# A change to a kernel

A Trainium2 kernel in Tile. Each change is traced through the code before it is run; then its result is given, and at the end why.

## The inputs

From the reference program:

~~~python
D_MODEL = 1024
BATCH = 1
SEQ = 1024
DEPTH = 1
MEM_LEN = 256
HEAD_DIM = 128
ATTN_HEADS = 6
ATTN_KV_HEADS = 2
ATTN_GROUP = ATTN_HEADS // ATTN_KV_HEADS
WINDOW = 128
BLOCK = 128
ROPE_DIM = HEAD_DIM // 4
ROPE_THETA = 500000.0
LRU_WIDTH = 768
LRU_BLOCKS = 6
LRU_BLOCK_W = LRU_WIDTH // LRU_BLOCKS
CONV_WIDTH = 4
CONV_LEFT = CONV_WIDTH // 2
LRU_C = 8.0
MEM_HEADS = 4
N_BRANCH = 3
PEER_HEADS = 8
PEER_KEYS = 128
PEER_EXPERTS = PEER_KEYS * PEER_KEYS
PEER_QDIM = 256
PEER_HALF = PEER_QDIM // 2
PEER_TOPK = 16
PEER_CHUNK = 128
EPS = 1e-6
NEG_INF = -1e30
ATTN_Q_W = ATTN_HEADS * HEAD_DIM
ATTN_KV_W = ATTN_KV_HEADS * HEAD_DIM
MEM_Q_W = MEM_HEADS * HEAD_DIM
GATE_W = N_BRANCH * D_MODEL
IN_W = ATTN_Q_W + 2 * ATTN_KV_W + 2 * LRU_WIDTH + MEM_Q_W + GATE_W
kernel_name = "hybrid_swa_rglru_mem_peer_encoder"
~~~

The reference program's inputs, by name, type and shape:

~~~text
x: float32 [1, 1024, 1024]
mem: float32 [1, 256, 1024]
positions: int32 [1, 1024]
g_mix: float32 [1, 1024]
g_mem: float32 [1, 1024]
w_in: float32 [1, 1024, 6400]
gate_b: float32 [1, 3072]
attn_sink: float32 [1, 6]
conv_w: float32 [1, 4, 768]
conv_b: float32 [1, 768]
lru_wr: float32 [1, 2, 6, 128, 128]
lru_br: float32 [1, 2, 768]
lru_wi: float32 [1, 2, 6, 128, 128]
lru_bi: float32 [1, 2, 768]
lru_lambda: float32 [1, 2, 768]
w_mem_kv: float32 [1, 1024, 1024]
p_attn: float32 [1, 768, 1024]
p_lru: float32 [1, 768, 1024]
p_mem: float32 [1, 512, 1024]
w_out: float32 [1, 1024, 1024]
g_ffn: float32 [1, 1024]
w_peer_q: float32 [1, 1024, 2048]
peer_sub_keys: float32 [1, 8, 2, 128, 128]
peer_u: float32 [1, 16384, 1024]
peer_v: float32 [1, 16384, 1024]
g_final: float32 [1024]
~~~

## The kernel

This version passes the check below. Parts that the changes do not touch are left out, as marked.

~~~python
from contextlib import ExitStack
import numpy as np
import concourse.bass as bass
import concourse.tile as tile
from concourse import mybir
from concourse._compat import with_exitstack
F32 = mybir.dt.float32
F32R = mybir.dt.float32r
BF = mybir.dt.bfloat16
I32 = mybir.dt.int32
U32 = mybir.dt.uint32
AF = mybir.ActivationFunctionType
OP = mybir.AluOpType
AX = mybir.AxisListType
PSUM = bass.MemoryType.PSUM
DRAM = bass.MemoryType.DRAM
T = 1024
D = 1024
DC = D // 128
NT = T // 128
M = 256
HD = 128
SCALE = HD ** -0.5
NEG = -1e30
EPS = 1e-6
NE = 16384
GROUPS = ["ddd", "gdd", "gg"]
BUDS = [((0.0,0.0,0.0),0), ((7.0,5.0,3.0),0), ((8.0,5.0,3.0),1)]
EARLY = 0
FIN = (2, 1)
PTV = (1,)
PTM = (1,)
GEND = 127
OJ = 2
UBE = 4
AOI = 1
GDC = 3.0
HSIDE = ("right", "left", "left")
LROWS = 4
HP = 3000
PB = (3, 2, 3)
PBA = (2, 3, 3)
PBM = (3, 1, 4)
RH = 2
BIG = 1.5 * 2.0 ** 23
RC = 0.5
RBUD = 2.0
WB = {"w_raw": 2, "w_hi": 3, "w_lo": 3}
WQ = {"w_raw": 1, "w_hi": 3, "w_lo": 3}
NHELD = 4
WAITG = 20.0
NS = 2
GS = 1
LO_E, LO_A, LO_B, LO_U, LO_V = "V", "PV", "P", "V", "V"
INP, DIR = False, False
UB = 6
RB = 2
VB = 6
SB = 2
GQ = 4
TG = 32
CQ, CK, CV, CX, CL, CM, CG = 0, 6, 8, 10, 16, 22, 26
BOUND = []
LENS = []
_p = 0
for _a in range(16):
    if _a:
        BOUND.append(_p)
    LENS.append(16 // (_a + 1))
    _p += 16 // (_a + 1)
NCAND = _p
@with_exitstack
def encoder_layer(ctx, tc, x, mem, pos, g_mix, g_mem, w_in, gate_b, sink, conv_w, conv_b, lru_wr, lru_br,
# ... lines 74 to 76 left out
    tiles = "".join(GROUPS)
    assert len(tiles) == NT
    ND = tiles.count("d")
    mkes = ExitStack()
    consts = mkes.enter_context(tc.tile_pool(name="consts", bufs=1, side="left"))
    small = ctx.enter_context(tc.tile_pool(name="small", bufs=4, side="right"))
    pes = ExitStack()
    pmm = ptr = pss = None
    def psum_banks(*bufs):
        nonlocal pmm, ptr, pss
        pes.close()
        pmm, ptr, pss = [pes.enter_context(tc.tile_pool(name=name, bufs=n, space=PSUM, reuse_waits="tile"))
                         for name, n in zip(("pmm", "ptr", "pss"), bufs)]
    psum_banks(*PB)
    dram = ctx.enter_context(tc.tile_pool(name="dram", bufs=1, space=DRAM))
    dense_tiles = [t for t in range(NT) if tiles[t] == "d"]
    br_d = dram.tile([16, 128, T], F32, name="br_d")
    xn_d = dram.tile([NT, 128, D], F32, name="xn_d")
    h2_d = dram.tile([NT, 128, D], F32, name="h2_d")
    ht_d = dram.tile([2, 128, DC, T], F32, name="ht_d")
    wl_d = dram.tile([6 * DC + DC + 16, 128, DC, 128], F32, name="wl_d")
    NTG = ND * 128 // TG
    if ND:
        g_d = dram.tile([NTG, 128, 128, TG], F32, name="g_d")
    gs_d = [dram.tile([128, 128, 128], F32, name=f"gs_d{k}") for k in range(NS)]
    def const(name, shape, src, dt=F32, eng=None):
        t = consts.tile(shape, dt, name=name)
        (eng or nc.sync).dma_start(t, src)
        return t
    jp = consts.tile([128, 128], I32, name="jp")
    nc.gpsimd.iota(jp, pattern=[[1, 128]], base=0, channel_multiplier=-1)
    ident = consts.tile([128, 128], F32, name="ident")
    nc.vector.tensor_scalar(ident, jp, 0.0, None, op0=OP.is_equal)
    iota_f = consts.tile([128, 128], F32, name="iota_f")
    nc.gpsimd.iota(iota_f, pattern=[[1, 128]], base=0, channel_multiplier=0, allow_small_or_imprecise_dtypes=True)
    tok_f = consts.tile([128, 1], F32, name="tok_f")
    nc.gpsimd.iota(tok_f, pattern=[[0, 1]], base=0, channel_multiplier=1, allow_small_or_imprecise_dtypes=True)
    gmix = const("gmix", [128, DC], g_mix)
    gmem = const("gmem", [128, DC], g_mem)
    gffn = const("gffn", [128, DC], g_ffn_c)
    rx = consts.tile([128, NT], F32, name="rx")
    def rsqrt(v, n, pool, y=None):
        if y is None:
            y = pool.tile([128, n], F32, name="rs_y")
        t = pool.tile([128, n], F32, name="rs_t")
        nc.vector.tensor_scalar(y.bitcast(I32), v.bitcast(I32), -0.5, 1597463007.0, op0=OP.mult, op1=OP.add)
        for _ in range(3):
            nc.vector.tensor_mul(t, y, y)
            nc.vector.scalar_tensor_tensor(t, t, -0.5, v, op0=OP.mult, op1=OP.mult)
            nc.vector.scalar_tensor_tensor(y, t, 1.5, y, op0=OP.add, op1=OP.mult)
        return y
    def rms(xts, junks, pool=None, to=None):
        pool = pool or small
        n = len(xts)
        v = pool.tile([128, n], F32, name="vv")
        for k in range(n):
            nc.scalar.activation(junks[k], xts[k], AF.Square, accum_out=v[:, k:k + 1])
        nc.vector.tensor_scalar(v, v, 1.0 / D, EPS, op0=OP.mult, op1=OP.add)
        return rsqrt(v, n, pool, to)
    def mm3(ps, terms, first=True, last=True):
        n = len(terms)
        for k, (lh, ll, rh, rl) in enumerate(terms):
            s = first and k == 0
            e = last and k == n - 1
            nc.tensor.matmul(ps, lh, rh, start=s, stop=False)
            nc.tensor.matmul(ps, lh, rl, start=False, stop=False)
            nc.tensor.matmul(ps, ll, rh, start=False, stop=e)
    turn = {}
    wpools = []
    def split(hi, lo, raw, engines):
        nc.scalar.activation(hi, raw, AF.Copy)
        k = turn[engines] = turn.get(engines, -1) + 1
        eng = nc.gpsimd if engines[k % len(engines)] == "P" else nc.vector
        eng.tensor_sub(lo, raw, hi)
    def ring(name, shape, dt):
        k = turn[name] = (turn.get(name, -1) + 1) % sum(n[name] for _, n in wpools)
        for pool, n in wpools:
            if k < n[name]:
                return pool.tile(shape, dt, name=name, bufs=n[name])
            k -= n[name]
    def load_w(src, engines, nc_=DC, key=None, again=False):
        his, los = [], []
        for hi, lo, n in load_halves(src, engines, nc_, key, again):
            his += [hi[:, c] for c in range(n)]
            los += [lo[:, c] for c in range(n)]
        return his, los
    def load_halves(src, engines, nc_=DC, key=None, again=False):
# ... lines 164 to 166 left out
        for a in range(0, nc_, 4):
            b = min(nc_, a + 4)
            hi = ring("w_hi", [128, 4, 128], F32R)
            lo = ring("w_lo", [128, 4, 128], F32R)
            if again:
                nc.scalar.activation(hi[:, :b - a], raw[:, a:b], AF.Copy)
                nc.sync.dma_start(lo[:, :b - a].bitcast(F32), wl_d[key, :, a:b])
            else:
                split(hi[:, :b - a], lo[:, :b - a], raw[:, a:b], engines)
                if key is not None:
                    nc.sync.dma_start(wl_d[key, :, a:b], lo[:, :b - a].bitcast(F32))
            out.append((hi, lo, b - a))
        return out
    def load_w256(wide, src0, src1, engines):
        hi = wide.tile([128, DC, 256], F32R, name="wv_hi", bufs=1)
        lo = wide.tile([128, DC, 256], F32R, name="wv_lo", bufs=1)
        for k, src in enumerate((src0, src1)):
            raw = ring("w_raw", [128, DC, 128], F32)
            nc.sync.dma_start(raw, src)
            split(hi[:, :, k * 128:(k + 1) * 128], lo[:, :, k * 128:(k + 1) * 128], raw, engines)
        return hi, lo
    def transposed(xs, gcol, hi, lo):
        n = len(xs)
        for dc in range(DC):
            p = ptr.tile([128, n, 128], F32, name="tr")
            for k in range(n):
                nc.tensor.transpose(p[:, k], xs[k][:, dc * 128:(dc + 1) * 128], ident)
            pv = p.rearrange("p a b -> p (a b)")
            nc.scalar.activation(hi[:, dc], pv, AF.Copy, scale=gcol[:, dc:dc + 1])
            nc.vector.scalar_tensor_tensor(lo[:, dc], pv, gcol[:, dc:dc + 1], hi[:, dc], op0=OP.mult,
                                           op1=OP.subtract)
    def normed(pool, srcs, to=None, have=None):
        n = len(srcs)
        xt = [pool.tile([128, D], F32, name="xin", bufs=n) for _ in srcs]
        xs = [pool.tile([128, D], F32, name="xs", bufs=n) for _ in srcs]
        for k in range(n):
            nc.sync.dma_start(xt[k], srcs[k])
        r = have if have is not None else rms(xt, xs, to=to)
        for k in range(n):
            nc.vector.tensor_scalar(xs[k], xt[k], r[:, k:k + 1], None, op0=OP.mult)
        return xs
    wp = mkes.enter_context(tc.tile_pool(name="wp", bufs=2, side="left"))
    wpools[:] = [(wp, WB)]
    with ExitStack() as pa:
        ahs = ExitStack()
        ah = ahs.enter_context(tc.tile_pool(name="ah", bufs=1, side="right", reuse_waits="tile"))
        h_hi = ah.tile([128, DC, T], F32R, name="h_hi")
        h_lo = ah.tile([128, DC, T], F32R, name="h_lo")
        def proj(src, evac, wide=2):
            hi, lo = load_w(src, LO_E)
            for nh in range(2):
                ps = pmm.tile([128, 512], F32, name="mm")
                sl = slice(nh * 512, (nh + 1) * 512)
                mm3(ps, [(hi[dc], lo[dc], h_hi[:, dc, sl], h_lo[:, dc, sl]) for dc in range(DC)])
                evac(ps, sl)
        mk = pa.enter_context(tc.tile_pool(name="memkv", bufs=1, side="left", reuse_waits="tile"))
        km = mk.tile([128, 4, M], F32, name="km")
        vm = mk.tile([128, 2, 512], F32, name="vm")
        with tc.tile_pool(name="memx", bufs=1, side="left", reuse_waits="tile") as mp, \
                tc.tile_pool(name="xa", bufs=1, side="left", reuse_waits="tile") as xa:
            m_hi = mp.tile([128, DC, M], F32R, name="m_hi")
            m_lo = mp.tile([128, DC, M], F32R, name="m_lo")
            def tokens(half):
                xs = normed(xa, [x[(half * 4 + k) * 128:(half * 4 + k + 1) * 128] for k in range(4)],
                            to=rx[:, half * 4:half * 4 + 4])
                hs_ = slice(half * 512, (half + 1) * 512)
                transposed(xs, gmix, h_hi[:, :, hs_], h_lo[:, :, hs_])
                nc.sync.dma_start(ht_d[0, :, :, hs_], h_hi[:, :, hs_].bitcast(F32))
                nc.sync.dma_start(ht_d[1, :, :, hs_], h_lo[:, :, hs_].bitcast(F32))
            def mem_k(h):
                hi, lo = load_w(w_mem[h], LO_E)
                ps = pmm.tile([128, M], F32, name="mm")
                mm3(ps, [(hi[dc], lo[dc], m_hi[:, dc], m_lo[:, dc]) for dc in range(DC)])
                nc.scalar.activation(km[:, h], ps, AF.Copy)
            def mem_v(q):
                hi, lo = load_w256(mp, w_mem[4 + 2 * q], w_mem[5 + 2 * q], LO_E)
                for mb in range(2):
                    ps = pmm.tile([128, 256], F32, name="mm")
                    sl = slice(mb * 128, (mb + 1) * 128)
                    mm3(ps, [(m_hi[:, dc, sl], m_lo[:, dc, sl], hi[:, dc], lo[:, dc]) for dc in range(DC)])
                    nc.scalar.activation(vm[:, mb, q * 256:(q + 1) * 256], ps, AF.Copy)
            xs = normed(mp, [mem[k * 128:(k + 1) * 128] for k in range(2)])
            transposed(xs, gmem, m_hi, m_lo)
            tokens(0)
# ... lines 251 to 255 left out
        aq = pa.enter_context(tc.tile_pool(name="aq", bufs=1, side="left", reuse_waits="tile"))
        qT = aq.tile([128, 8, T], F32, name="qT")
        vt = aq.tile([128, NT, 256], F32, name="vt")
        with tc.tile_pool(name="lru", bufs=1, side="left", reuse_waits="tile") as lp, \
                tc.tile_pool(name="lruc", bufs=1, side="left", reuse_waits="tile") as lc:
            wr = lc.tile([128, 2, 6, 128], F32, name="wr")
            nc.sync.dma_start(wr, lru_wr)
            wi = lc.tile([128, 2, 6, 128], F32, name="wi")
            nc.sync.dma_start(wi, lru_wi)
            cw = lc.tile([128, 6, 4], F32, name="cw")
            nc.sync.dma_start(cw, conv_w)
            cb = lc.tile([128, 6], F32, name="cb")
            nc.sync.dma_start(cb, conv_b)
            rb = lc.tile([128, 3, 12], F32, name="rb")
# ... lines 270 to 272 left out
            hb = lc.tile([128, 2, 12], F32, name="hb")
            nc.vector.tensor_scalar(hb, rb[:, 0:2], 0.5, None, op0=OP.mult)
            sp = lc.tile([128, 6, 12], F32, name="sp")
# ... lines 276 to 291 left out
            def conv(b):
                xp = lp.tile([128, T + 3], F32, name="xp")
                nc.gpsimd.memset(xp[:, 0:2], 0.0)
                nc.gpsimd.memset(xp[:, T + 2:T + 3], 0.0)
                proj(w_in[CX + b], lambda ps, sl: nc.scalar.activation(xp[:, sl.start + 2:sl.stop + 2], ps, AF.Copy))
                xc = lp.tile([128, T], F32, name="xc", bufs=2)
                nc.scalar.activation(xc, xp[:, 0:T], AF.Identity, scale=cw[:, b, 0:1], bias=cb[:, b:b + 1])
                for j in range(1, 4):
                    nc.vector.scalar_tensor_tensor(xc, xp[:, j:j + T], cw[:, b, j:j + 1], xc, op0=OP.mult, op1=OP.add)
                return xc
            def gelu_gate(b):
                gl = lp.tile([128, T], F32, name="gl", bufs=2)
                proj(w_in[CL + b], lambda ps, sl: nc.scalar.activation(gl[:, sl], ps, AF.Gelu_apprx_tanh))
                return gl
            def recur(b, xc, gl):
                hs = []
                dirs = []
                for d in range(2):
                    c = d * 6 + b
                    tr = lp.tile([128, T], F32, name="l_r", bufs=2)
                    ti = lp.tile([128, T], F32, name="l_i", bufs=2)
                    for wt, dst, k in ((wr, tr, 0), (wi, ti, 1)):
                        for nh in range(2):
                            ps = pss.tile([128, 512], F32, name="ss")
                            sl = slice(nh * 512, (nh + 1) * 512)
                            nc.tensor.matmul(ps, wt[:, d, b], xc[:, sl], start=True, stop=True)
                            nc.scalar.activation(dst[:, sl], ps, AF.Tanh, scale=0.5, bias=hb[:, k, c:c + 1])
                    th = lp.tile([128, T], F32, name="l_t", bufs=2)
                    nc.scalar.activation(th, tr, AF.Tanh, scale=sp2[:, c:c + 1], bias=sp2[:, c:c + 1])
                    nc.scalar.activation(tr, tr, AF.Exp, scale=sp4n[:, c:c + 1], bias=sp4n[:, c:c + 1])
                    dirs.append((tr, ti, th))
                for d in range(2):
                    tr, ti, th = dirs[d]
                    aa = lp.tile([128, T], F32, name="l_a", bufs=2)
                    nc.vector.tensor_scalar(tr, tr, 0.5, 0.5, op0=OP.mult, op1=OP.add)
                    nc.vector.scalar_tensor_tensor(aa, th, 1.0, tr, op0=OP.add, op1=OP.mult)
                    nc.scalar.activation(th, th, AF.Sqrt)
                    nc.vector.scalar_tensor_tensor(tr, aa, 2.0, tr, op0=OP.subtract, op1=OP.mult)
                    nc.vector.tensor_scalar(aa, tr, -2.0, -1.0, op0=OP.mult, op1=OP.add)
                    nc.vector.scalar_tensor_tensor(ti, ti, 1.0, xc, op0=OP.add, op1=OP.mult)
                    nc.vector.tensor_mul(th, th, tr)
                    nc.vector.tensor_mul(ti, ti, th)
                    if d == 0:
                        nc.vector.tensor_tensor_scan(tr, aa, ti, 0.0, op0=OP.mult, op1=OP.add)
                    else:
                        nc.vector.tensor_tensor_scan(tr[:, ::-1], aa[:, ::-1], ti[:, ::-1], 0.0, op0=OP.mult, op1=OP.add)
                    hs.append(tr)
                nc.vector.tensor_add(hs[0], hs[0], hs[1])
                nc.vector.scalar_tensor_tensor(gl, hs[0], -1.0, gl, op0=OP.mult, op1=OP.mult)
                nc.sync.dma_start(br_d[6 + b], gl)
            xc = conv(0)
            for b in range(6):
                gl = gelu_gate(b)
                after = conv(b + 1) if b < 5 else None
                recur(b, xc, gl)
                xc = after
        with tc.tile_pool(name="rope", bufs=1, side="left", reuse_waits="tile") as rp:
            zero = rp.tile([128, 512], F32, name="zero")
            nc.vector.memset(zero, 0.0)
            for k in range(NS):
                for q in range(8):
                    nc.gpsimd.dma_start(gs_d[k][:, q * 16:q * 16 + 16, :].rearrange("j (a b) t -> j a (b t)", a=4),
                                        zero[:, None, :].to_broadcast([128, 4, 512]))
            pi = rp.tile([32, T], I32, name="pi")
            nc.sync.dma_start(pi, pos.to_broadcast([32, T]))
            cosT = rp.tile([32, T], F32, name="cosT")
            sinT = rp.tile([32, T], F32, name="sinT")
            ang = rp.tile([32, T], F32, name="ang")
            fr = rp.tile([32, 2], F32, name="fr")
            nc.sync.dma_start(fr[:, 0:1], inv_freq)
            nc.sync.dma_start(fr[:, 1:2], sgn)
            nc.vector.tensor_copy(ang, pi)
            nc.vector.tensor_scalar(ang, ang, fr[:, 0:1], None, op0=OP.mult)
            n1 = rp.tile([32, T], F32, name="n1")
            n2 = rp.tile([32, T], F32, name="n2")
            nc.vector.tensor_scalar(n1, ang, float(np.float32(1 / (2 * np.pi))), None, op0=OP.mult)
            big = 1.5 * 2.0 ** 23
            nc.vector.tensor_scalar(n1, n1, big, None, op0=OP.add)
            nc.vector.tensor_scalar(n1, n1, -big, None, op0=OP.add)
            nc.vector.tensor_scalar(n2, n1, big * 4096, None, op0=OP.add)
            nc.vector.tensor_scalar(n2, n2, -big * 4096, None, op0=OP.add)
            nc.vector.tensor_sub(n1, n1, n2)
            rest = 2 * np.pi
            for k in range(3):
                if k < 2:
# ... lines 377 to 380 left out
                rest -= cpart
                for nn in (n2, n1):
                    nc.vector.scalar_tensor_tensor(ang, nn, -cpart, ang, op0=OP.mult, op1=OP.add)
            pif = float(np.float32(3.1415925))
            nc.vector.tensor_scalar(ang, ang, pif, -pif, op0=OP.min, op1=OP.max)
            nc.scalar.activation(sinT, ang, AF.Sin)
            nc.vector.tensor_scalar(sinT, sinT, fr[:, 1:2], None, op0=OP.mult)
            nc.scalar.activation(ang, ang, AF.Abs)
            nc.vector.tensor_scalar(ang, ang, -1.0, float(np.float32(np.pi / 2)), op0=OP.mult, op1=OP.add)
            nc.scalar.activation(cosT, ang, AF.Sin)
            for h in (6, 7, 0, 1, 2, 3, 4, 5):
                def ev(ps, sl, h=h):
                    nc.scalar.activation(qT[:, h, sl], ps, AF.Copy)
                proj(w_in[CQ + h], ev)
                rot = rp.tile([32, T], F32, name="rot", bufs=2)
                nc.sync.dma_start(rot[0:16], qT[16:32, h])
                nc.sync.dma_start(rot[16:32], qT[0:16, h])
                nc.vector.tensor_mul(rot, rot, sinT)
                nc.vector.tensor_mul(qT[0:32, h], qT[0:32, h], cosT)
                nc.vector.tensor_add(qT[0:32, h], qT[0:32, h], rot)
            hi, lo = load_w256(rp, w_in[CV], w_in[CV + 1], LO_E)
            for t in range(NT):
                ps = pmm.tile([128, 256], F32, name="mm")
                sl = slice(t * 128, (t + 1) * 128)
                mm3(ps, [(h_hi[:, dc, sl], h_lo[:, dc, sl], hi[:, dc], lo[:, dc]) for dc in range(DC)])
                nc.scalar.activation(vt[:, t], ps, AF.Copy)
        mp = pa.enter_context(tc.tile_pool(name="mema", bufs=1, side="left", reuse_waits="tile"))
        qm = mp.tile([128, 4, T], F32, name="qm")
        for h in range(4):
            proj(w_in[CM + h], lambda ps, sl, h=h: nc.scalar.activation(qm[:, h, sl], ps, AF.Copy))
        ahs.close()
        keep = ctx.enter_context(tc.tile_pool(name="keep", bufs=1, side="right", reuse_waits="tile"))
        psum_banks(*PBA)
        gbv = keep.tile([128, 24], F32, name="gbv")
        nc.sync.dma_start(gbv, gate_b)
        nc.vector.tensor_scalar(gbv, gbv, 0.5, None, op0=OP.mult)
        bnd = keep.tile([128, 2, 256], BF, name="bnd")
        lens = keep.tile([128, 8, 15], F32, name="lens")
        nc.sync.dma_start(lens.rearrange("p a b -> p (a b)"), len_row.to_broadcast([128, 120]))
        def memory_block(n):
            qs = slice(n * 128, (n + 1) * 128)
            sm = mp.tile([128, 4, M], F32, name="sm", bufs=2)
            st = small.tile([128, 3, 4], F32, name="stm")
            for hh in range(2):
                ps = pss.tile([128, 2, M], F32, name="ss")
                for k in range(2):
                    nc.tensor.matmul(ps[:, k], qm[:, 2 * hh + k, qs], km[:, 2 * hh + k], start=True, stop=True)
                nc.vector.tensor_reduce(out=st[:, 0, 2 * hh:2 * hh + 2], in_=ps, axis=AX.X, op=OP.max)
                nc.vector.tensor_scalar(st[:, 0, 2 * hh:2 * hh + 2], st[:, 0, 2 * hh:2 * hh + 2], -SCALE, None, op0=OP.mult)
                for k in range(2):
                    h = 2 * hh + k
                    nc.scalar.activation(sm[:, h], ps[:, k], AF.Exp, scale=SCALE, bias=st[:, 0, h:h + 1],
                                         accum_out=st[:, 1, h:h + 1])
# ... lines 434 to 436 left out
            po = pmm.tile([128, 4, 128], F32, name="mm")
            pts = []
            for mb in range(2):
                p = ptr.tile([128, 4, 128], F32, name="tr")
                for h in range(4):
                    nc.tensor.transpose(p[:, h], sm[:, h, mb * 128:(mb + 1) * 128], ident)
                pt = mp.tile([128, 4, 128], F32, name="ptm", bufs=4)
                if mb in PTM:
                    nc.vector.tensor_copy(pt, p)
                else:
                    nc.scalar.activation(pt, p, AF.Copy)
                pts.append(pt)
            for h in range(4):
                for mb in range(2):
                    nc.tensor.matmul(po[:, h], vm[:, mb, h * 128:(h + 1) * 128], pts[mb][:, h], start=(mb == 0),
                                     stop=(mb == 1))
            ob = mp.tile([128, 4, 128], F32, name="obm", bufs=2)
            nc.vector.tensor_copy(ob, po)
            nc.sync.dma_start(br_d[12:16, :, qs].rearrange("c p t -> p c t"), ob)
        with tc.tile_pool(name="att", bufs=2, side="left", reuse_waits="tile") as ap:
            maskb = ap.tile([128, 384], F32, name="maskb", bufs=1)
# ... lines 458 to 460 left out
            snk = ap.tile([128, 6], F32, name="snk", bufs=1)
            nc.sync.dma_start(snk, sink.to_broadcast([128, 6]))
            bndf = ap.tile([128, 512], F32, name="bndf", bufs=1)
            nc.sync.dma_start(bndf, bounds.to_broadcast([128, 512]))
            nc.vector.tensor_copy(bnd.rearrange("p a b -> p (a b)"), bndf)
            for n in range(NT):
                b0, b1 = max(0, n - 1), min(NT, n + 2)
                W = (b1 - b0) * 128
                off = (b0 - (n - 1)) * 128
                qs = slice(n * 128, (n + 1) * 128)
                for kv in range(2):
                    sp_ = ap.tile([128, 3, 384], F32, name="sp_", bufs=3)
                    for g in range(3):
                        ps = pss.tile([128, 384], F32, name="ss")
                        nc.tensor.matmul(ps[:, :W], qT[:, kv * 3 + g, qs], qT[:, 6 + kv, b0 * 128:b1 * 128],
                                         start=True, stop=True)
                        nc.vector.tensor_add(sp_[:, g, :W], ps[:, :W], maskb[:, off:off + W])
                    st = small.tile([128, 5, 3], F32, name="st")
# ... lines 479 to 491 left out
                    po = pmm.tile([128, 384], F32, name="mm")
                    for s in range(b1 - b0):
                        p = ptr.tile([128, 3, 128], F32, name="tr")
                        for g in range(3):
                            nc.tensor.transpose(p[:, g], sp_[:, g, s * 128:(s + 1) * 128], ident)
                        pt = ap.tile([128, 384], F32, name="pt", bufs=3)
                        if s in PTV:
                            nc.vector.tensor_copy(pt, p.rearrange("p a b -> p (a b)"))
                        else:
                            nc.scalar.activation(pt, p.rearrange("p a b -> p (a b)"), AF.Copy)
                        nc.tensor.matmul(po, vt[:, b0 + s, kv * 128:(kv + 1) * 128], pt, start=(s == 0),
                                         stop=(s == b1 - b0 - 1))
                    ob = ap.tile([128, 3, 128], F32, name="ob")
                    nc.vector.tensor_copy(ob.rearrange("p a b -> p (a b)"), po)
                    nc.sync.dma_start(br_d[kv * 3:kv * 3 + 3, :, qs].rearrange("c p t -> p c t"), ob)
                memory_block(n)
    psum_banks(*PBM)
    mk = mkes.enter_context(tc.tile_pool(name="mk", bufs=1, side="left", reuse_waits="tile"))
    rt = ctx.enter_context(tc.tile_pool(name="rt", bufs=1, side="right", reuse_waits="tile"))
# ... lines 511 to 513 left out
    def pump(budget, rows=0):
        credits[0] += budget
        while credits[0] > 0 and background:
            cost = next(background[0], None)
            if cost is None:
                background.pop(0)
            else:
                credits[0] -= cost
        if not background:
            credits[0] = 0.0
        gathers.run(min(rows, EARLY - gathers.done))
    def top_keys(rt, v1, ix, sc):
        s2 = rt.tile([128, 128], F32, name="s2", bufs=2)
        nc.vector.max(out=v1[:, 0:8], in_=sc)
        nc.vector.max_index(ix[:, 0:8], v1[:, 0:8], sc)
        nc.vector.match_replace(out=s2, in_to_replace=v1[:, 0:8], in_values=sc, imm_value=-3e38)
        nc.vector.max(out=v1[:, 8:16], in_=s2)
        nc.vector.max_index(ix[:, 8:16], v1[:, 8:16], s2)
    def routing(rt, t, v1, ix):
        ixf = rt.tile([128, 8, 2, 16], BF, name="ixf")
# ... lines 534 to 536 left out
        cand = rt.tile([128, 8, NCAND], F32, name="cand")
        o = 0
        for a in range(8):
            n = LENS[a]
            nc.vector.tensor_add(cand[:, :, o:o + n], vv[:, :, 0, a:a + 1].to_broadcast([128, 8, n]), vv[:, :, 1, 0:n])
            yield 0.25
            o += n
        nc.vector.tensor_add(cand[:, :, o:o + 8], vv[:, :, 0, 8:16], vv[:, :, 1, 0:1].to_broadcast([128, 8, 8]))
        yield 0.25
        bv = rt.tile([128, 8, 16], F32, name="bv")
        bp = rt.tile([128, 8, 16], U32, name="bp")
        for h in range(8):
            c2 = rt.tile([128, NCAND], F32, name="c2", bufs=2)
# ... lines 550 to 559 left out
        bpf = rt.tile([128, 8, 16], BF, name="bpf")
# ... lines 561 to 563 left out
        sel = (mk if own else rt).tile([128, 2, 128], F32, name=f"sel{t}" if own else "sel")
        gate = (keep if tiles[t] == "g" else mk).tile([128, 128], F32, name=f"gate{t}")
        gt = gate.rearrange("p (a b) -> p a b", a=8)
        nc.vector.tensor_sub(gt, bv, bv[:, :, 0:1].to_broadcast([128, 8, 16]))
        yield 0.25
        pk = rt.tile([128, 8, 15], F32, name="pk")
# ... lines 570 to 575 left out
        st = rt.tile([128, 8, 16], F32, name="stt")
        stb = rt.tile([128, 8, 16], BF, name="stb")
        for h0 in range(0, 8, RH):
            hs = slice(h0, h0 + RH)
            ge = rt.tile([128, RH, 16, 16], BF, name="ge")[:, :, 0:15]
            nc.vector.tensor_tensor(ge, bpf[:, hs, None, :].to_broadcast([128, RH, 15, 16]),
                                    bnd[:, 0, 0:240].rearrange("p (a b) -> p a b", a=15)[:, None].to_broadcast([128, RH, 15, 16]),
                                    op=OP.is_ge)
            yield RC / 2
            gx = rt.tile([128, RH, 16, 16], F32, name="gx")[:, :, 0:15]
            nc.vector.tensor_mul(gx, ge, pk[:, hs, :, None].to_broadcast([128, RH, 15, 16]))
            yield RC
            nc.vector.tensor_reduce(out=st[:, hs], in_=gx.rearrange("p a b c -> p a c b"), axis=AX.X, op=OP.add)
            yield RC
        nc.vector.scalar_tensor_tensor(st, ixf[:, :, 0, 0:1].to_broadcast([128, 8, 16]), 64.0, st, op0=OP.mult, op1=OP.add)
        yield 0.2
        nc.vector.tensor_scalar(fi, st, 1.0 / 64, 0.4921875, op0=OP.mult, op1=OP.subtract)
# ... lines 593 to 602 left out
        for h0 in range(0, 8, RH):
            hs = slice(h0, h0 + RH)
            ge = rt.tile([128, RH, 16, 16], BF, name="ge")
            nc.vector.tensor_tensor(ge, stb[:, hs, None, :].to_broadcast([128, RH, 16, 16]),
                                    bnd[:, 1].rearrange("p (a b) -> p a b", a=16)[:, None].to_broadcast([128, RH, 16, 16]),
                                    op=OP.is_equal)
            yield RC / 2
            nc.vector.tensor_mul(ge, ge, ixf[:, hs, 1, :][:, :, :, None].to_broadcast([128, RH, 16, 16]))
            yield RC
            nc.vector.tensor_reduce(out=fj[:, hs], in_=ge.rearrange("p a b c -> p a c b"), axis=AX.X, op=OP.add)
            yield RC
        sm = rt.tile([128, 2, 8], F32, name="gsm")
# ... lines 615 to 617 left out
        yield 0.25
        nc.vector.tensor_mul(gt, gt, sm[:, 1][:, :, None].to_broadcast([128, 8, 16]))
        yield 0.25
        if tiles[t] == "g":
            idx = keep.tile([128, 128], I32, name=f"idx{t}")
# ... lines 623 to 625 left out
        elif dense_tiles.index(t) < NS:
            idx = mk.tile([128, 128], I32, name=f"idx{t}")
# ... lines 628 to 634 left out
    def after(ins, other):
        tc.add_manual_dep(ins, other.name, mybir.DependencyInfo(mybir.DependencyClass.Sync, mybir.DependencyReason.DATA),
                          reason="scattered gates")
    def scatter_gates(t, d):
        idx, gate = route[t]
        flat = gs_d[d].rearrange("j i (t o) -> (j i t) o", o=1)
        before = []
        for h in range(8):
            now = []
            for q in range(h * 16, h * 16 + 16):
# ... lines 645 to 649 left out
                for other in before:
                    after(ins, other)
                now.append(ins)
            before = now
            yield 0.2
        landed[d] = before
    def merge_group(gi, t0, n):
        N = n * 128
        tok = slice(t0 * 128, t0 * 128 + N)
        BUD, ROWS = BUDS[gi]
        def pool(name, bufs=1):
            return tc.tile_pool(name=name, bufs=bufs, side="left", reuse_waits="tile")
        with pool("wq") as wq, pool("mgm") as mm_, ExitStack() as hps:
            wpools[:] = [(wp, WB), (wq, WQ)]
            turn.update(w_raw=-1, w_hi=-1, w_lo=-1)
            mg = mm_.tile([128, DC, N], F32, name="mg")
            hp = hps.enter_context(tc.tile_pool(name="hp", bufs=1, side=HSIDE[gi], reuse_waits="tile"))
            hh = hp.tile([128, DC, N], F32R, name="hh")
            hl = hp.tile([128, DC, N], F32R, name="hl")
            with tc.high_priority(offset=HP):
                for dc in range(0, DC, 2):
                    nc.sync.dma_start(hh[:, dc:dc + 2].bitcast(F32), ht_d[0, :, dc:dc + 2, tok])
                    nc.sync.dma_start(hl[:, dc:dc + 2].bitcast(F32), ht_d[1, :, dc:dc + 2, tok])
            with pool("mg1") as s1:
                for br, c0, ncx in ((1, 6, 6), (0, 0, 6), (2, 12, 4)):
                    bts = []
                    for c in range(ncx):
                        raw = s1.tile([128, N], F32, name="b_raw", bufs=2)
                        nc.sync.dma_start(raw, br_d[c0 + c, :, tok])
                        bt = s1.tile([128, 2, N], F32R, name="b_hl", bufs=7)
                        split(bt[:, 0], bt[:, 1], raw, LO_E)
                        bts.append(bt)
                    for f in range(DC):
                        hi, lo = load_w(w_in[CG + br * 8 + f], LO_B, DC, br * 8 + f, gi > 0)
                        pg = pmm.tile([128, N], F32, name="mm")
                        mm3(pg, [(hi[dc], lo[dc], hh[:, dc], hl[:, dc]) for dc in range(DC)])
                        sg = s1.tile([128, N], F32, name="sg", bufs=2)
# ... lines 687 to 689 left out
                        pp = pmm.tile([128, N], F32, name="mm")
# ... lines 691 to 698 left out
            with pool("mg2") as s2:
                xn = s2.tile([128, n, D], F32, name="xn")
                for k in range(n):
                    nc.sync.dma_start(xn[:, k], x[(t0 + k) * 128:(t0 + k + 1) * 128])
                with pool("mgh") as sh:
                    mh = sh.tile([128, DC, N], F32R, name="mh")
                    ml = sh.tile([128, DC, N], F32R, name="ml")
# ... lines 706 to 709 left out
                    pos = [pl.tile([128, 512], F32, name="mm" if q < 3 else "ss") for q, pl in enumerate(pls)]
# ... lines 711 to 722 left out
                hp = hps.enter_context(tc.tile_pool(name="hp", bufs=1, side="right", reuse_waits="tile"))
                hh = hp.tile([128, DC, N], F32R, name="hh")
                hl = hp.tile([128, DC, N], F32R, name="hl")
                with pool("mgx") as sx:
                    xss = [sx.tile([128, D], F32, name="xs", bufs=n) for k in range(n)]
                    r = rms([xn[:, k] for k in range(n)], xss)
                    if "g" in GROUPS[gi]:
                        grb = sx.tile([128, D], F32, name="grb")
# ... lines 731 to 745 left out
            with tc.tile_pool(name="mg3", bufs=1, side="right", reuse_waits="tile") as s3:
                v1 = [rt.tile([128, 16, 16], F32, name="v1", bufs=4) for k in range(n)]
                ix = [rt.tile([128, 16, 16], U32, name="ix", bufs=4) for k in range(n)]
                for f in range(16):
                    hi, lo = load_w(w_pq[f], LO_B, DC, 56 + f, gi > 0)
                    ps = pmm.tile([128, N], F32, name="mm")
                    mm3(ps, [(hi[dc], lo[dc], hh[:, dc], hl[:, dc]) for dc in range(DC)])
                    qp = s3.tile([128, N], F32, name="qp", bufs=2)
                    nc.scalar.activation(qp, ps, AF.Copy)
                    skt = s3.tile([128, 128], F32, name="skt", bufs=3)
                    nc.sync.dma_start(skt, subk[:, f])
                    p = pss.tile([128, n, 128], F32, name="ss")
                    for k in range(n):
                        nc.tensor.matmul(p[:, k], qp[:, k * 128:(k + 1) * 128], skt, start=True, stop=True)
                    sc = s3.tile([128, n, 128], F32, name="sc", bufs=3)
# ... lines 761 to 769 left out
    class Gathers:
        def __init__(self, ts):
            self.steps = [(t, ph, q) for t in ts for ph in range(2) for q in range(128)]
            self.issued = self.done = 0
            self.g_final = self.ending = None
            self.u, self.st = {}, {}
            self.ring, self.pos = [None] * UBE, 0
        def buffer(self):
            pool = self.ring[self.pos % len(self.ring)]
            self.pos += 1
            if pool is None:
                return gath.tile([128, D], F32, name="u", bufs=UBE)
            return pool.tile([128, D], F32, name="ux", bufs=UB - UBE)
        def widen(self, pool):
            self.ring, self.pos = [pool] * (UB - UBE) + [None] * UBE, 0
        def issue(self):
# ... lines 786 to 788 left out
            if t not in self.st:
                idx = route[t][0]
                h2 = gath.tile([128, D], F32, name="h2g", bufs=1)
                nc.sync.dma_start(h2, h2_d[t])
                ac = gath.tile([128, 128], F32, name="ac")
# ... lines 794 to 799 left out
        def op(self):
# ... lines 801 to 805 left out
            if ph == 0:
                nc.vector.tensor_tensor_reduce(out=u, in0=u, in1=h2, scale=1.0, scalar=0.0, op0=OP.mult,
                                               op1=OP.add, accum_out=ac[:, q:q + 1])
                if q == 8:
                    acc = self.st[t][3] = gath.tile([128, D], F32, name="accg", bufs=1)
# ... lines 811 to 825 left out
        def finish(self, t, acc, junk):
            v = gath.tile([128, 1], F32, name="vv")
            nc.scalar.activation(junk, acc, AF.Square, accum_out=v)
            for _ in range(FIN[0]):
                yield
            nc.vector.tensor_scalar(v, v, 1.0 / D, EPS, op0=OP.mult, op1=OP.add)
            r = rsqrt(v, 1, gath)
            for _ in range(FIN[1]):
                yield
            nc.vector.scalar_tensor_tensor(acc, acc, r, self.g_final, op0=OP.mult, op1=OP.mult)
            nc.sync.dma_start(out[t * 128:(t + 1) * 128], acc)
        def run(self, n):
            for _ in range(n):
                if self.done < len(self.steps) and self.steps[self.done][0] not in route:
                    return
                while self.issued < min(len(self.steps), self.done + len(self.ring)):
                    if self.steps[self.issued][0] not in route:
                        break
                    self.issue()
                self.op()
    gathers = Gathers([t for t in range(NT) if tiles[t] == "g"])
    def dense_gates(t, d):
        dp = dgs[0]
        yield WAITG
        selT = dp.tile([128, 3, 128], F32, name="selT")
        p = ptr.tile([128, 3, 128], F32, name="tr")
# ... lines 852 to 854 left out
        selN = dp.tile([128, 2, 128], F32, name="selN")
        nc.scalar.activation(selN, selT[:, ::2], AF.Copy, scale=-1.0)
        yield 0.5
        def one_hots(tt):
            oj = dp.tile([128, 4, 128], F32, name="oj", bufs=OJ)
# ... lines 860 to 863 left out
            for r in range(4):
                oi = dp.tile([128, 128], F32, name="oi", bufs=4 * OJ)
# ... lines 866 to 875 left out
        for g in range(128 // TG):
            gs = dp.tile([128, 128, TG], F32, name="gs", bufs=1)
            for q in range(TG // 4):
                p = pss.tile([128, 4, 128], F32, name="ss")
# ... lines 880 to 889 left out
    def dense_experts(ga, late):
# ... lines 891 to 899 left out
        with tc.tile_pool(name="de", bufs=2, side="left", reuse_waits="tile") as dp, \
                tc.tile_pool(name="pacc", bufs=1, space=PSUM, reuse_waits="tile") as pacc, \
                tc.tile_pool(name="pde", bufs=2, space=PSUM, reuse_waits="tile") as pde, \
                tc.manual_schedule():
            for name, shape, bufs, dt in (("c_hi", [128, nd], 2 * SB, F32R), ("c_lo", [128, nd], 2 * SB, F32R),
# ... lines 905 to 907 left out
                dp.tile(shape, dt, name=name, bufs=bufs)
            ga.widen(dp)
            held = {o: pacc.tile([128, 512], F32, name=f"acc{o[0]}{o[1]}") for o in hold}
            accs = dp.tile([128, ND - NHELD // 2, D], F32, name="accs", bufs=1)
            ur, vr, us, cs, vs, gqs = {}, {}, {}, {}, {}, {}
            def load(i):
                if i >= 128:
                    return
                ur[i] = dp.tile([128, DC, 128], F32, name="u_raw", bufs=RB)
                nc.sync.dma_start(ur[i], u_t[i])
            def load_g(i):
                if i >= 128:
                    return
                if i % GS == 0:
                    gq = gqs[i // GS, 0] = dp.tile([128, NS, GS, 128], F32, name="gqs", bufs=3)
                    for k in range(NS):
                        ins = nc.sync.dma_start(gq[:, k], gs_d[k][:, i:i + GS]).ins
                        for other in landed.pop(k, ()):
                            after(ins, other)
                if i % GQ == 0:
                    gq = gqs[i // GQ, 1] = dp.tile([128, (nd - NS * 128) // TG, GQ, TG], F32, name="gq", bufs=2)
                    nc.sync.dma_start(gq, g_d[NS * 128 // TG:NTG, :, i:i + GQ].rearrange("g p i t -> p g i t"))
            def load_v(i, dh):
                if i >= 128:
                    return
                vr[i, dh] = dp.tile([128, 512], F32, name="v_raw", bufs=VB)
                nc.sync.dma_start(vr[i, dh], v_tab[i * 128:(i + 1) * 128, dh * 512:dh * 512 + 512])
            def lows(eng):
                return nc.gpsimd if eng == "P" else nc.vector
            def split_u(i):
                if i >= 128:
                    return None
                raw = ur.pop(i)
                uh = dp.tile([128, DC, 128], F32R, name="u_hi", bufs=2)
                ul = dp.tile([128, DC, 128], F32R, name="u_lo", bufs=2)
                nc.scalar.activation(uh, raw, AF.Copy)
                us[i] = (uh, ul)
                return lambda: lows(LO_U).tensor_sub(ul, raw, uh)
            def split_v(i, dh):
                vh = dp.tile([128, 512], F32R, name="v_hi", bufs=2 * SB)
                vl = dp.tile([128, 512], F32R, name="v_lo", bufs=2 * SB)
                raw = vr.pop((i, dh))
                nc.scalar.activation(vh, raw, AF.Copy)
                vs[i, dh] = (vh, vl)
                return lambda: lows(LO_V).tensor_sub(vl, raw, vh)
            def up(i):
                ps = pde.tile([128, 2, 512], F32, name="pu", bufs=1)
# ... lines 955 to 962 left out
                ge = dp.tile([128, nd], F32, name="ge", bufs=1)
                nc.scalar.activation(ge.rearrange("p (a b) -> p a b", a=2), ps[:, :, :nh], AF.Gelu_apprx_tanh)
                return ge
            def gate(i, ge, k):
                m = NS * 128
                if k == 0:
                    gv = ge[:, :m].rearrange("p (k t) -> p k t", t=128)
                    nc.vector.tensor_mul(gv, gv, gqs[i // GS, 0][:, :, i % GS])
                else:
                    gv = ge[:, m:].rearrange("p (g t) -> p g t", t=TG)
                    nc.vector.tensor_mul(gv, gv, gqs[i // GQ, 1][:, :, i % GQ])
            def high(i, ge):
                cs[i] = (dp.tile([128, nd], F32R, name="c_hi", bufs=2 * SB),
                         dp.tile([128, nd], F32R, name="c_lo", bufs=2 * SB))
                nc.scalar.activation(cs[i][0], ge, AF.Copy)
            def low(i, ge):
                ch, cl = cs[i]
                nc.vector.tensor_sub(cl, ge, ch)
            def down(i0, o, end=False):
# ... lines 982 to 985 left out
                if ps is None:
                    ps = pde.tile([128, 512], F32, name="pv")
# ... lines 988 to 995 left out
                if not DIR:
                    ev = dp.tile([128, 512], F32, name="ev", bufs=3)
# ... lines 998 to 1006 left out
            ga.g_final = dp.tile([128, D], F32, name="gfr", bufs=1)
            nc.sync.dma_start(ga.g_final, g_final.to_broadcast([128, D]))
            credit = 0
            def route_some(budget):
                while budget > 0 and late:
                    cost = next(late[0], None)
                    if cost is None:
                        late.pop(0)
                    else:
                        budget -= cost
# ... lines 1017 to 1070 left out
            junk = dp.tile([128, D], F32, name="u_raw", bufs=RB)
            xts = {k: accs[:, k - NHELD // 2] for k in range(NHELD // 2, ND)}
            for k in range(NHELD // 2):
                xts[k] = dp.tile([128, D], F32, name="ux", bufs=UB - UBE)
                nc.sync.dma_start(xts[k], xn_d[dense_tiles[k]])
            def add_last(k, dh):
                ds_ = slice(dh * 512, dh * 512 + 512)
                nc.vector.tensor_add(xts[k][:, ds_], down(128 - SB, (k, dh), True), xts[k][:, ds_])
            def end(k, r, eng):
                if eng is nc.gpsimd:
                    nc.scalar.activation(xts[k], xts[k], AF.Copy, scale=r)
                    eng.tensor_mul(xts[k], xts[k], ga.g_final)
                else:
                    eng.scalar_tensor_tensor(xts[k], xts[k], r, ga.g_final, op0=OP.mult, op1=OP.mult)
                nc.sync.dma_start(out[dense_tiles[k] * 128:(dense_tiles[k] + 1) * 128], xts[k])
# ... lines 1086 to 1099 left out
    for gi, group in enumerate(GROUPS):
        last = gi == len(GROUPS) - 1
        if last:
            h2k = ctx.enter_context(tc.tile_pool(name="h2k", bufs=1, side="right", reuse_waits="tile"))
            h2_hi = h2k.tile([128, DC, ND * 128], F32R, name="h2_hi")
            h2_lo = h2k.tile([128, DC, ND * 128], F32R, name="h2_lo")
# ... lines 1106 to 1111 left out
        if gi == 0:
            dgs.append(mkes.enter_context(tc.tile_pool(name="dg", bufs=2, side="left", reuse_waits="tile")))
            gath = ctx.enter_context(tc.tile_pool(name="gath", bufs=2, side="right", reuse_waits="tile"))
# ... lines 1115 to 1121 left out
def layout(inp):
    a = {k: np.asarray(v) for k, v in inp.items()}
    ct = np.ascontiguousarray
    def col(v):
        return ct(v.reshape(-1, 128).T)
    def wch(w, n):
        return ct(w.reshape(-1, 128, w.shape[1] // n, n).transpose(2, 1, 0, 3))
# ... lines 1129 to 1133 left out
    len_row = np.tile(np.asarray(LENS[:15], np.float32), 8)[None]
# ... lines 1135 to 1167 left out
_OUTS = [((T, D), "float32")]
def kernel(**inputs):
# ... lines 1170 to 1174 left out
    for name, a in layout(inputs).items():
        arrays[f"in_{name}_dram"] = a
        args.append(nc.dram_tensor(f"in_{name}_dram", a.shape, mybir.dt.from_np(a.dtype), kind="ExternalInput").ap())
    for i, (shape, dtype) in enumerate(_OUTS):
        args.append(nc.dram_tensor(f"out_{i}_dram", shape, mybir.dt.from_np(np.dtype(dtype)), kind="ExternalOutput").ap())
# ... lines 1180 to 1184 left out
~~~

## The check

Each version is built for the chip and then run in the instruction-level simulator with its race detector on. The run must end, and the outputs must be finite and agree with the reference within bounds. A version can fail by a data race, a semaphore race, a deadlock, NaN or inf, wrong values, a read of memory that it has not written, or a refusal by the build. The simulator fills memory that was never written with NaN and refuses most reads of bytes that still belong to an earlier tile. Tile gives a tile its slot at its first write; tiles of one tag take their slots in the order in which the code first writes them, while other ready work may be reordered; a deadlock over slots is found when the kernel is built.

## Change 1, to the kernel above

~~~diff
--- before.py
+++ after.py
@@ -32,6 +32,7 @@
 PTM = (1,)
 GEND = 127
 OJ = 2
+QM = ((0,), (1,), (2,), (), (), ())
 UBE = 4
 AOI = 1
 GDC = 3.0
@@ -253,9 +254,12 @@
             tokens(1)
             for q in range(2):
                 mem_v(q)
+        mp = pa.enter_context(tc.tile_pool(name="mema", bufs=1, side="left", reuse_waits="tile"))
+        qm = [mp.tile([128, T], F32, name=f"qm{h}") for h in range(3)]
+        def mem_q(h):
+            proj(w_in[CM + h], lambda ps, sl: nc.scalar.activation(qm[h][:, sl], ps, AF.Copy))
         aq = pa.enter_context(tc.tile_pool(name="aq", bufs=1, side="left", reuse_waits="tile"))
         qT = aq.tile([128, 8, T], F32, name="qT")
-        vt = aq.tile([128, NT, 256], F32, name="vt")
         with tc.tile_pool(name="lru", bufs=1, side="left", reuse_waits="tile") as lp, \
                 tc.tile_pool(name="lruc", bufs=1, side="left", reuse_waits="tile") as lc:
             wr = lc.tile([128, 2, 6, 128], F32, name="wr")
@@ -322,7 +326,7 @@
                     dirs.append((tr, ti, th))
                 for d in range(2):
                     tr, ti, th = dirs[d]
-                    aa = lp.tile([128, T], F32, name="l_a", bufs=2)
+                    aa = lp.tile([128, T], F32, name="l_a")
                     nc.vector.tensor_scalar(tr, tr, 0.5, 0.5, op0=OP.mult, op1=OP.add)
                     nc.vector.scalar_tensor_tensor(aa, th, 1.0, tr, op0=OP.add, op1=OP.mult)
                     nc.scalar.activation(th, th, AF.Sqrt)
@@ -343,27 +347,32 @@
             for b in range(6):
                 gl = gelu_gate(b)
                 after = conv(b + 1) if b < 5 else None
+                for h in QM[b]:
+                    mem_q(h)
                 recur(b, xc, gl)
                 xc = after
-        with tc.tile_pool(name="rope", bufs=1, side="left", reuse_waits="tile") as rp:
+        av = pa.enter_context(tc.tile_pool(name="av", bufs=1, side="left", reuse_waits="tile"))
+        vt = av.tile([128, NT, 256], F32, name="vt")
+        with tc.tile_pool(name="rope", bufs=1, side="left", reuse_waits="tile") as rp, ExitStack() as rts:
             zero = rp.tile([128, 512], F32, name="zero")
             nc.vector.memset(zero, 0.0)
             for k in range(NS):
                 for q in range(8):
                     nc.gpsimd.dma_start(gs_d[k][:, q * 16:q * 16 + 16, :].rearrange("j (a b) t -> j a (b t)", a=4),
                                         zero[:, None, :].to_broadcast([128, 4, 512]))
-            pi = rp.tile([32, T], I32, name="pi")
-            nc.sync.dma_start(pi, pos.to_broadcast([32, T]))
             cosT = rp.tile([32, T], F32, name="cosT")
             sinT = rp.tile([32, T], F32, name="sinT")
-            ang = rp.tile([32, T], F32, name="ang")
             fr = rp.tile([32, 2], F32, name="fr")
             nc.sync.dma_start(fr[:, 0:1], inv_freq)
             nc.sync.dma_start(fr[:, 1:2], sgn)
+            rq = rts.enter_context(tc.tile_pool(name="angles", bufs=1, side="left", reuse_waits="tile"))
+            pi = rq.tile([32, T], I32, name="pi")
+            nc.sync.dma_start(pi, pos.to_broadcast([32, T]))
+            ang = rq.tile([32, T], F32, name="ang")
             nc.vector.tensor_copy(ang, pi)
             nc.vector.tensor_scalar(ang, ang, fr[:, 0:1], None, op0=OP.mult)
-            n1 = rp.tile([32, T], F32, name="n1")
-            n2 = rp.tile([32, T], F32, name="n2")
+            n1 = rq.tile([32, T], F32, name="n1")
+            n2 = rq.tile([32, T], F32, name="n2")
             nc.vector.tensor_scalar(n1, ang, float(np.float32(1 / (2 * np.pi))), None, op0=OP.mult)
             big = 1.5 * 2.0 ** 23
             nc.vector.tensor_scalar(n1, n1, big, None, op0=OP.add)
@@ -388,26 +397,27 @@
             nc.scalar.activation(ang, ang, AF.Abs)
             nc.vector.tensor_scalar(ang, ang, -1.0, float(np.float32(np.pi / 2)), op0=OP.mult, op1=OP.add)
             nc.scalar.activation(cosT, ang, AF.Sin)
+            rts.close()
+            rw = rts.enter_context(tc.tile_pool(name="turns", bufs=1, side="left", reuse_waits="tile"))
             for h in (6, 7, 0, 1, 2, 3, 4, 5):
                 def ev(ps, sl, h=h):
                     nc.scalar.activation(qT[:, h, sl], ps, AF.Copy)
                 proj(w_in[CQ + h], ev)
-                rot = rp.tile([32, T], F32, name="rot", bufs=2)
+                rot = rw.tile([32, T], F32, name="rot", bufs=2)
                 nc.sync.dma_start(rot[0:16], qT[16:32, h])
                 nc.sync.dma_start(rot[16:32], qT[0:16, h])
                 nc.vector.tensor_mul(rot, rot, sinT)
                 nc.vector.tensor_mul(qT[0:32, h], qT[0:32, h], cosT)
                 nc.vector.tensor_add(qT[0:32, h], qT[0:32, h], rot)
-            hi, lo = load_w256(rp, w_in[CV], w_in[CV + 1], LO_E)
+            hi, lo = load_w256(rw, w_in[CV], w_in[CV + 1], LO_E)
             for t in range(NT):
                 ps = pmm.tile([128, 256], F32, name="mm")
                 sl = slice(t * 128, (t + 1) * 128)
                 mm3(ps, [(h_hi[:, dc, sl], h_lo[:, dc, sl], hi[:, dc], lo[:, dc]) for dc in range(DC)])
                 nc.scalar.activation(vt[:, t], ps, AF.Copy)
-        mp = pa.enter_context(tc.tile_pool(name="mema", bufs=1, side="left", reuse_waits="tile"))
-        qm = mp.tile([128, 4, T], F32, name="qm")
-        for h in range(4):
-            proj(w_in[CM + h], lambda ps, sl, h=h: nc.scalar.activation(qm[:, h, sl], ps, AF.Copy))
+        mq = pa.enter_context(tc.tile_pool(name="memq", bufs=1, side="left", reuse_waits="tile"))
+        qm.append(mq.tile([128, T], F32, name="qm3"))
+        mem_q(3)
         ahs.close()
         keep = ctx.enter_context(tc.tile_pool(name="keep", bufs=1, side="right", reuse_waits="tile"))
         psum_banks(*PBA)
@@ -424,7 +434,7 @@
             for hh in range(2):
                 ps = pss.tile([128, 2, M], F32, name="ss")
                 for k in range(2):
-                    nc.tensor.matmul(ps[:, k], qm[:, 2 * hh + k, qs], km[:, 2 * hh + k], start=True, stop=True)
+                    nc.tensor.matmul(ps[:, k], qm[2 * hh + k][:, qs], km[:, 2 * hh + k], start=True, stop=True)
                 nc.vector.tensor_reduce(out=st[:, 0, 2 * hh:2 * hh + 2], in_=ps, axis=AX.X, op=OP.max)
                 nc.vector.tensor_scalar(st[:, 0, 2 * hh:2 * hh + 2], st[:, 0, 2 * hh:2 * hh + 2], -SCALE, None, op0=OP.mult)
                 for k in range(2):
~~~

### Trace

1. Hunks in order.
 - `QM = ((0,), (1,), (2,), (), (), ())` is a new constant.
 - Pool `mema` opens before `aq`, on the left. It holds `qm0`..`qm2`, each [128, 1024] F32. `mem_q(h)` is new. `vt` leaves `aq`.
 - `l_a` goes from two slots to one.
 - `mem_q(h)` is called between `conv(b + 1)` and `recur(b, ...)`.
 - Pool `av` holds `vt`. Pool `angles` holds `pi`, `ang`, `n1`, `n2`. Pool `turns` holds `rot`, `wv_hi`, `wv_lo`. The stack `rts` lives inside the `rope` scope.
 - Pool `memq` holds `qm3`, and `mem_q(3)` fills it.
 - The score matmul reads `qm[2 * hh + k][:, qs]`.

2. Every head must be written before it is read. b=0 runs `for h in QM[0]`, so `mem_q(0)`; b=1 gives head 1; b=2 gives head 2; b=3..5 run none. Later `qm.append(...)` makes index 3 and `mem_q(3)` writes it. Each `proj` calls `evac(ps, sl)` twice, with sl 0:512 and 512:1024, so all 1024 columns are filled. In `memory_block`, hh=0 reads indices 0 and 1, and hh=1 reads 2 and 3. For n=0 `qs` is 0:128, for n=7 it is 896:1024. The lambda no longer binds h as a default, but it runs inside `mem_q`, where h is the parameter, so each head lands in its own tile.

3. Operands of the new projection: `w_in[CM + h]` is weight block 22+h, as before. `h_hi` and `h_lo` were filled by `tokens(0)` and `tokens(1)`, and stay live until `ahs.close()`, which follows `mem_q(3)`. The output is a PSUM [128, 512] F32 tile, one full bank. The evacuation is ScalarE PSUM to SBUF, which that engine may do. The score matmul takes a [128, 128] F32 stationary slice with unit step, the same shape and values as `qm[:, 2 * hh + k, qs]`.

4. Does the inserted `mem_q` tie a knot with the rings? At b=0 the writing order is `xp`/`xc` for block 0, `gl` 0, `xp`/`xc` for block 1, `qm0`, then `recur(0)`. `xc` has two slots: block 0 is live and block 1 takes the second. `gl` holds one live slot. `mem_q` takes `w_raw`, `w_hi`, `w_lo` and `mm` slots, whose earlier users are finished projections with readers independent of `recur`. At b=2 the same holds with `xc` blocks 2 and 3. At b=5 there is no conv and no `mem_q`. Nothing in `mem_q` needs a tile that `recur` must free.

5. `l_a` with one slot: d=0 first writes `aa` in `scalar_tensor_tensor(aa, th, 1.0, tr, ...)`, and its last reader is the scan for d=0. d=1 first writes its `aa` after that scan in code order. The d=0 chain needs `tr`, `ti`, `th` of direction 0, `xc` and one Sqrt, none from direction 1's second half. Both directions' `tr`, `ti`, `th` fit their two slots. `hs` keeps `tr`, not `aa`, so the slot is free when d=1, and later block b+1, ask. The scan for d=1 reads its own `aa` reversed. No cycle, and no old value is read.

6. Pool nesting on the left. After `memx` and `xa` close: `memkv`, `mema`, `aq`, then `lru`, `lruc`. These last two close, then `av` and `rope` open, then `angles`. `rts.close()` removes `angles` while it is the top; `turns` goes in the same place. On scope exit `rts`, the later context manager, unwinds first, then `rope`. `memq` then follows `av`, and `att` follows `memq`. This is last in, first out throughout.

7. `turns` may overlay `angles`. Readers of `angles` end with `nc.scalar.activation(cosT, ang, AF.Sin)`. `cosT`, `sinT` and `fr` stay in `rope`, so the rotation loop for h=6 through h=5 reads live tiles. `rot` is first written by two DMAs, rows 0:16 and 16:32. Tile generates the waits of the new tile on the old ones' accessors. `pi` is still written by its DMA before `tensor_copy(ang, pi)`. The later `wv_hi`/`wv_lo` have slots of their own beside `rot`, so no reuse arises there.

8. `vt` is first written in the loop `for t in range(NT)` after `load_w256(rw, ...)`, inside `rope`, with `av` already open and outliving it. t=0 writes `vt[:, 0]`, t=7 writes `vt[:, 7]`. The attention matmul reads `vt[:, b0 + s, ...]`, at most index 7.

9. Space in the LRU phase, the largest touched. The visible `memory_block` still allocates from `mp`: `sm` 2 x 4 KiB, `ptm` 4 x 2, `obm` 2 x 2, which is 20 KiB. Counting only `qm0`..`qm2`, the change is +12 (qm) -8 (vt) -4 (l_a) = 0. If the pool keeps room for all its tags from its opening, the change is +20.
 - Left, whole-pool count: consts about 1.7, `wp` 8+6+6 = 20, `memkv` 8, `mema` 32, `aq` 32, `lru` 4+8+8+8+8+8+4 = 48, `lruc` about 12.7: about 154.4 KiB.
 - Right: `ah` 64, `small` about 1.
 - Together: about 219.4 KiB.
 The Trainium skill (SBUF) gives 224 KiB active and about 208 usable after a 16 KiB descriptor scratch. Is 208 the limit here?

10. The passing dense phase tests that number.
 - `de`: c_hi 10, c_lo 10, u_raw 8, u_hi 8, u_lo 8, v_raw 12, v_hi 8, v_lo 8, gqs 3, gq 12, ge 2.5, ev 6, accs 12, ux 8, gfr 4: 119.5 KiB.
 - Right: `h2k` 40, `gath` about 25.1, `rt` at most about 18 from printed tiles only, `keep` about 4.6, `small` about 1: at most about 88.7.
 The sum is at most about 208.2 KiB before the tiles on unseen lines. The code that passes therefore appears to be built with a smaller scratch than 16 KiB; the setup lines in `kernel` are left out. With a limit nearer 224, 219.4 fits, while keeping a second `l_a` would give 223.4. The exact limit is not printed, so this stays the one open risk.

11. Rope phase, whole-pool count: 1.7+20+8+32+32+8, plus `rope` about 10, plus max(16, 24), is about 135.7 left and 65 right: 200.7 KiB, below the LRU phase. The attention phase has lost `ah` on the right and is far smaller. The removed four-head loop had no explicit waits of its own; Tile makes the waits of the new writes.

12. Weighing: dataflow, slot order, nesting and operand rules close without a fault. The riskiest new access is the early write to `qm0` in `mema`, over bytes used earlier by `memx` and `xa`. It is closed by opening that pool after their scopes end with `reuse_waits="tile"`. The remaining doubt is a build refusal for space through the `sm`, `ptm`, `obm` tags. The forecast is a pass.

Verdict before the run: it passes the check (chance of passing: 81 in 100).

### Result

The version was refused by the build.

~~~text
ValueError: Not enough space for pool "lruc" with 12.65625 kb per partition, max_allocated=0 in MemoryType.SB. There was 1.28125 kb per partition left
  Pool allocated at kernel.py:264
  line 1191, in kernel: encoder_layer(tc, *args)
~~~

## Trying a fix

Steps 9 and 12 found it: `mema` carries `sm`, `ptm` and `obm`, 20 KiB, through the LRU phase. `lruc` asks 12.65625, 1.28125 was left, so 11.375 KiB is missing. These attention tiles belong in `memq`, opened after `lruc` closes.

~~~diff
--- before.py
+++ after.py
@@ -416,6 +416,6 @@
                 mm3(ps, [(h_hi[:, dc, sl], h_lo[:, dc, sl], hi[:, dc], lo[:, dc]) for dc in range(DC)])
                 nc.scalar.activation(vt[:, t], ps, AF.Copy)
-        mq = pa.enter_context(tc.tile_pool(name="memq", bufs=1, side="left", reuse_waits="tile"))
-        qm.append(mq.tile([128, T], F32, name="qm3"))
+        mp = pa.enter_context(tc.tile_pool(name="memq", bufs=1, side="left", reuse_waits="tile"))
+        qm.append(mp.tile([128, T], F32, name="qm3"))
         mem_q(3)
         ahs.close()
~~~

`memory_block` looks up `mp` when it is called, so its tiles go to `memq`, while `qm0` to `qm2` stay in `mema`. The LRU phase drops by 20 KiB against 11.375 missing, leaving about 8.6. With `qm3`, `memq` holds 24 KiB, about 171 KiB in all while `ah` is still open. The early queries now run for the first time, over bytes of `memx` and `xa`; that reuse is the remaining risk, and a pass is likely. Chance of passing: 84 in 100.

The patched version passed the check.

The pass confirms that moving the memory-attention tiles out of `mema` clears the shortage, and that the early query writes are sound for the check; the patched version was not run on a chip. The patch cures the fault and keeps `QM`, `angles`, `turns` and the single `l_a`, none of which was tried alone. By the code, `mq.tile` at the three printed `mp.tile` calls in `memory_block` would put the same tiles in `memq`; that form was not tried. The try names `xa` wrongly: `memx` opened before `xa` on the left and its printed tiles hold 48 KiB, so the 12 KiB of `qm0` to `qm2` lie over bytes of `memx` alone.

## Why change 1 failed

The rule comes from the message: a pool must fit, at its full size, in the bytes left when it is allocated. A pool's size includes tags whose first write comes much later.

Before the change `mema` opened only after `lru` and `lruc` had closed, so none of its tiles was charged to that phase, which stood near 199.4 KiB.

On a chip. The build refuses this version, so no program exists and nothing reaches a chip.

The trace in hindsight. Step 10 went wrong: "The code that passes therefore appears to be built with a smaller scratch than 16 KiB". Step 9 had counted 219.4 KiB with every `mema` tag and had named 208 as usable, which already forecast the refusal.

Step 10 set this aside for a dense-phase sum of 208.2, made of rounded terms and of an `rt` figure that rests on printed tiles, among them `sel`, although `(mk if own else rt)` picks its pool by a condition on a line that is not printed. An excess of 0.2 KiB lies inside that error and could not support a limit 16 KiB higher. The message, set against step 9's list, puts the limit near 208.

Step 9 also left open whether a pool counts all its tags at opening. The remainder in the message agrees only with the count that includes the later tiles, and the patched version, which moves them and nothing else, passes. Step 12 then ranked the certain refusal as a remaining doubt, and it wrongly put `qm0` over bytes of `xa` as well as `memx`.

To carry over. When a pool is opened earlier or kept open longer, charge each phase it spans with every tag the pool will ever hold, and compare with the documented limit of about 208 KiB. A sum of another phase that misses that limit by a rounding error is no evidence for a larger one.
